# A change to a kernel

A Trainium2 kernel in raw Bass. Each change is traced through the code before it is run; then its result is given, and at the end why.

## The inputs

From the reference program:

~~~python
D_MODEL = 1024
BATCH = 1
SEQ = 512
DEPTH = 1
HEAD_DIM = 64
D_MIX = D_MODEL
D_MOBA = D_MIX // 2
D_RET = D_MIX - D_MOBA
N_HEADS_MOBA = D_MOBA // HEAD_DIM
N_HEADS_RET = D_RET // HEAD_DIM
N_PROJ = 3 * D_MOBA + 4 * D_RET
MOBA_BLOCK = 256
MOBA_TOPK = 3
Q_BLOCK = 128
RET_CHUNK = 256
REL_BUCKETS = 32
REL_MAX_DIST = 128
ROPE_BASE = 10000.0
D_FF = ((8 * D_MODEL // 3 + 255) // 256) * 256
CONV_WIDTH = 3
EPS = 1e-6
NEG = -1e30
kernel_name = 'hybrid_moba_retention_block'
_drawn_inputs = setup_inputs
def setup_inputs(seed: int = 0) -> dict:
    key = jax.random.key(seed)
    ks = jax.random.split(key, 12)
    L = DEPTH
    def nrm(k, shape, scale):
        return jax.random.normal(k, shape, jnp.float32) * scale
    return {
        'x': nrm(ks[0], (BATCH, SEQ, D_MODEL), 1.0),
        'norm_mix_pre': 1.0 + nrm(ks[1], (L, D_MODEL), 0.05),
        'w_in': nrm(ks[2], (L, D_MODEL, N_PROJ), D_MODEL ** -0.5),
        'rel_bias': nrm(ks[3], (REL_BUCKETS, N_HEADS_MOBA), 0.5),
        'w_out': nrm(ks[4], (L, D_MIX, D_MODEL), D_MIX ** -0.5),
        'norm_mix_post': 1.0 + nrm(ks[5], (L, D_MODEL), 0.05),
        'norm_ffn_pre': 1.0 + nrm(ks[6], (L, D_MODEL), 0.05),
        'w_up': nrm(ks[7], (L, D_MODEL, 2 * D_FF), D_MODEL ** -0.5),
        'conv_w': nrm(ks[8], (L, CONV_WIDTH, 2 * D_FF), CONV_WIDTH ** -0.5),
        'conv_b': nrm(ks[9], (L, 2 * D_FF), 0.02),
        'w_down': nrm(ks[10], (L, D_FF, D_MODEL), D_FF ** -0.5),
        'norm_ffn_post': 1.0 + nrm(ks[11], (L, D_MODEL), 0.05),
    }
def setup_inputs(seed=0):
    import zlib
    import numpy as np
    out = dict(_drawn_inputs(seed))
    spreads = {}
    factors = {'conv_b': 3.396}
    for name, (base, spread) in spreads.items():
        noise = np.random.default_rng([zlib.crc32(name.encode()), seed]).standard_normal(out[name].shape)
        drawn = base * np.exp(spread * noise) if base else spread * noise
        out[name] = __import__('jax').numpy.asarray(drawn.astype(out[name].dtype))
    for name, factor in factors.items():
        out[name] = (out[name] * factor).astype(out[name].dtype)
    return out
~~~

## The kernel

This version passes the check below. Parts that the changes do not touch are left out, as marked.

~~~python
import math
from contextlib import ExitStack
import concourse.bass as bass
import numpy as np
from concourse import mybir
F32 = mybir.dt.float32
F32R = mybir.dt.float32r
ALU = mybir.AluOpType
ACT = mybir.ActivationFunctionType
AX = mybir.AxisListType
P = 128
SEQ, D = 512, 1024
HD = 64
HEADS = 8
DMIX = HEADS * HD
PAIRS = HEADS // 2
DFF = 2816
FT = DFF // P
KT = D // P
ST = SEQ // P
EPS = 1e-6
# ... lines 22 to 24 left out
KA, QA, VA, KR, QR, VR, GR = range(7)
NU = 7
OUT0 = NU * PAIRS
UP0 = OUT0 + 2 * KT
DOWN0 = UP0 + 2 * FT
SWEEP = FT // 2
LAST_UNIT = DOWN0 + 2 * SWEEP
SLOTS = 4
def slot_of(n):
    if n < OUT0:
# ... lines 35 to 47 stand in the diff
    if POOL_FROM <= n < POOL_TO:
        return n + 1 - POOL_FROM
    return n + 1 if n < POOL_FROM else n + 1 - (POOL_TO - POOL_FROM)
def at_turn(f, n, i, per_turn):
    if isinstance(i, int):
        return f(n + i * per_turn)
    a, b = f(n + per_turn), f(n + 2 * per_turn)
    return (b - a) * i + (2 * a - b)
def window(dram, head, rows):
    return bass.AP(dram, head * VEC, [[1, P], [VEC, rows], [1, SEQ]])
def build(nc, x, norm_mix_pre, w_in, rel_bias, w_out, norm_mix_post, norm_ffn_pre, w_up,
          conv_w, conv_b, w_down, norm_ffn_post, rotary, decay, onehot, out):
    ctx = ExitStack()
    with ctx:
        def sb(name, shape, dt=F32):
            return ctx.enter_context(nc.sbuf_tensor(name, shape, dt))
        def sem(name):
            return ctx.enter_context(nc.semaphore(name))
# ... lines 66 to 71 left out
        ident = sb("ident", [P, P])
# ... lines 73 to 81 left out
        neghalf = sb("neghalf", [P, 8])
        sumsq = sb("sumsq", [P, 16])
        meansq = sb("meansq", [P, 16])
        rstd = sb("rstd", [P, 16])
        osum = sb("osum", [P, 2 * ST, 2])
        negmax = sb("negmax", [P, HEADS])
        rowsum = sb("rowsum", [P, HEADS])
        rowinv = sb("rowinv", [P, HEADS])
# ... lines 90 to 94 left out
        work = sb("work", [P, 11776])
        def part(at, n):
            return work[:, at:at + n]
# ... lines 98 to 103 stand in the diff
        gate = part(4608, 512)
        rotc, rots = part(5120, 512), part(5632, 512)
# ... lines 106 to 116 left out
        ojunk = part(6144, 512)
# ... lines 118 to 120 left out
        djunk = part(FT * SEQ, 512)
# ... lines 122 to 124 left out
        bank = [ctx.enter_context(nc.psum_tensor(f"bank{b}", [P, 512], F32)) for b in range(8)]
        UNIT_BANK = [0, 1, 0, 1, 0, 1, 7]
        S_BANK, T_BANK, YA_BANK, YR_BANK = (2, 3), (4, 5), 6, 7
        O_BANK = [(0, 1), (5, 6), (2, 3), (4, 7)]
        H_BANK = [(2, 3), (4, 5), (6, 7), (2, 3)] + O_BANK
        UP_BANK = [0, 1, 5, 6]
        DOWN_BANK = [(2, 3, 4, 7), (0, 1, 5, 6)]
        x_loaded = [sem(f"x_loaded{s}") for s in range(ST)]
        raw_loaded = [sem(f"raw_loaded{s}") for s in range(SLOTS)]
# ... lines 134 to 151 left out
        w_hi, w_lo, w_lo_pool, unit_done = sem("w_hi"), sem("w_lo"), sem("w_lo_pool"), sem("unit_done")
        def lo_sem(n):
            return w_lo_pool if POOL_FROM <= n < POOL_TO else w_lo
        evacuated = sem("evacuated")
        swapped, cos_done, sin_done, rotated = sem("swapped"), sem("cos_done"), sem("sin_done"), sem("rotated")
        gate_tanh, gate_sigmoid, gate_ready = sem("gate_tanh"), sem("gate_sigmoid"), sem("gate_ready")
        aq_double, rq_double = sem("aq_double"), sem("rq_double")
# ... lines 159 to 165 stand in the diff
        r_sum, r_neg, r_centered, r_sq = sem("r_sum"), sem("r_neg"), sem("r_centered"), sem("r_sq")
# ... lines 167 to 173 stand in the diff
        f_hi, f_lo = sem("f_hi"), sem("f_lo")
        down_rows, down_gained, down_added = sem("down_rows"), sem("down_gained"), sem("down_added")
# ... lines 176 to 179 left out
        w_down_v = w_down[0].rearrange("(k p) n -> p k n", p=P)
        bias_dram = nc.dram_tensor("bias_vectors", (HEADS, VEC), F32, kind="Internal")
        def width(t):
            return P * (t + 1)
# ... lines 184 to 188 left out
        def _(sp):
            def load_x(s):
                sp.dma_start(xs[:, s, :], x[0, s * P:(s + 1) * P, :]).then_inc(x_loaded[s], 16)
            def load(n, i, per_turn, source, k_major=True):
                c = slot_of(n)
                if not (isinstance(i, int) and freed_at(n + i * per_turn) == 0):
                    m = n if isinstance(i, int) else n + per_turn
                    last_unit = freed_at(m + (i * per_turn if isinstance(i, int) else 0)) - 1
                    sp.wait_ge(lo_sem(last_unit), at_turn(lambda k: lo_count(freed_at(k) - 1), n, i, per_turn))
                    if not isinstance(i, int):
                        sp.sem_inc(load_granted, 1)
                dst = raw[:, c, :]
                if k_major:
                    dst = dst.rearrange("p (k n) -> p k n", n=source.shape[-1])
                sp.dma_start(dst, source).then_inc(raw_loaded[c], 16)
            def load_turn(i, j0=0, j1=NU):
# ... lines 205 to 212 stand in the diff
            load_x(3)
            sp.wait_ge(const_set, 2)
            sp.dma_start(relb[0:BUCKETS, :], rel_bias).then_inc(relb_loaded, 16)
            sp.dma_start(oneh, onehot).then_inc(oneh_loaded, 16)
            sp.dma_start(convrows[:, 0:3, :], conv_w[0].rearrange("j (t p) -> t j p", p=P)).then_inc(taps_loaded, 16)
            sp.dma_start(convrows[:, 3, :], conv_b[0].rearrange("(t p) -> t p", p=P)).then_inc(cbias_loaded, 16)
            load_turn(0, 2, 4)
            sp.dma_start(rot[:], rotary).then_inc(rot_loaded, 16)
            sp.dma_start(gains[:, 1, :], norm_mix_post[0].partition_broadcast(P)).then_inc(gains1_loaded, 16)
            load_turn(0, 4, NU)
            with sp.Fori(1, PAIRS) as i:
                load_turn(i)
            for n in range(2 * KT):
                load(OUT0 + n, 0, 0, w_out_v[:, n % KT, :], k_major=False)
            with sp.Fori(0, SWEEP) as i:
                for j in range(4):
                    side, half = j % 2, j // 2
                    load(UP0 + j, i, 4, w_up_v[:, :, bass.ds(side * DFF + half * P + i * (2 * P), P)])
# ... lines 231 to 237 stand in the diff
            for s in range(ST):
                for half in range(2):
                    sp.wait_ge(down_added, 2 * s + half + 1)
                    sp.dma_start(out[0, s * P:(s + 1) * P, half * 512:half * 512 + 512],
                                 finished(s, half)).then_inc(out_stored, 16)
            sp.wait_ge(out_stored, 16 * 2 * ST)
        @block.gpsimd
        def _(pool):
            pool.memset(neghalf[:], -0.5).then_inc(const_set, 1)
# ... lines 247 to 249 left out
            pool.memset(ident[:], 0.0).then_inc(ident_set, 1)
            pool.wait_ge(ident_set, 1)
            pool.affine_select(out=ident[:], in_=ident[:], compare_op=ALU.not_equal, fill=1.0, base=0,
                               pattern=[[-1, P]], channel_multiplier=1).then_inc(ident_set, 1)
            pool.wait_ge(ident_set, 2)
            def row_rstd(t, src):
                nc.gpsimd.tensor_scalar(meansq[:, t:t + 1], src, 1.0 / D, EPS, ALU.mult, ALU.add).then_inc(ms_done, 1)
                pool.wait_ge(ms_done, t + 1)
# ... lines 258 to 269 stand in the diff
                pool.wait_ge(w_hi, n + 1)
                nc.gpsimd.tensor_tensor(ws[:, c, 1, :], raw[:, c, :], ws[:, c, 0, :].bitcast(F32),
                                        ALU.subtract).then_inc(w_lo_pool, 1)
            def x_rstd(s):
                pool.wait_ge(sq_done, s + 1)
                row_rstd(s, sumsq[:, s:s + 1])
            x_rstd(0)
            x_rstd(1)
            split_lo(0)
# ... lines 279 to 284 stand in the diff
            def group_rstd(k):
                pool.wait_ge(r_var, k + 1)
                nc.gpsimd.tensor_scalar(gms[:], gvar[:], 1.0 / HD, EPS, ALU.mult, ALU.add).then_inc(r_ms, 1)
                pool.wait_ge(r_ms, k + 1)
                nc.gpsimd.tensor_tensor(grstd[:], gms[:], neghalf[:], ALU.pow).then_inc(r_rstd, 1)
            def rotary_sum(i, side):
                pool.wait_ge(sin_done, 2 * i + side + 1)
                nc.gpsimd.tensor_tensor(rotc, rotc, rots, ALU.add).then_inc(rotated, 1)
            def double_keys(keys, hi, signal, i, last_lo):
                pool.wait_ge(hi, 2 * i + 1)
                pool.wait_ge(w_lo_pool, lo_count(last_lo))
                for h in range(2):
                    own, other = slice(HD * h, HD * h + HD), slice(HD * (1 - h), HD * (1 - h) + HD)
                    nc.gpsimd.tensor_copy(keys[other, h, :], keys[own, h, :]).then_inc(signal, 1)
                    pool.wait_ge(signal, 2 * i + h + 1)
            for i in range(PAIRS):
# ... lines 301 to 307 stand in the diff
                if i:
                    pool.wait_ge(r_decayed, 8 * i)
                pool.dma_start(dtab, window(decay.tensor, 2 * i, 2)).then_inc(dtab_loaded, 16)
                split_lo(NU * i + 5)
# ... lines 312 to 333 left out
        def _(pe):
# ... lines 335 to 337 left out
            def turn_rows(t):
                banks = H_BANK[t]
                pe.wait_ge(h_rows, t + 1)
                for half in range(2):
                    if t == 3:
                        pe.wait_ge(h_lo, 2)
                    for k in range(4):
                        c = (4 * half + k) * P
                        ins = nc.tensor.transpose(bank[banks[half]][:, k * P:(k + 1) * P],
                                                  hrow[:, t % 2, c:c + P], ident[:])
                    ins.then_inc(h_turned, 1)
            def column_unit(n, dst, m0, m1, part=slice(0, SEQ), finish=True):
                c = slot_of(n)
                for m in range(m0, m1):
                    k, p = divmod(m, 3)
                    cols = slice(k * P, (k + 1) * P)
                    ins = three(dst[:, part], ws[:, c, 0, cols], ws[:, c, 1, cols], hT[:, 0, k, part], hT[:, 1, k, part],
                                p, m == 0, m == 23)
                if m1 == 24 and finish:
                    ins.then_inc(unit_done, 1)
# ... lines 358 to 360 left out
            FRONT, BACK = slice(0, SEQ // 2), slice(SEQ // 2, SEQ)
# ... lines 362 to 378 left out
            def ret_values(k):
                pe.wait_ge(evacuated, 2 * k + 2)
                pe.wait_ge(a_probsT, 8 * k + 8)
                for t in range(ST):
                    ins = nc.tensor.transpose(bank[T_BANK[0]][:, t * P:(t + 1) * P], vR[:, t * P:(t + 1) * P], ident[:])
# ... lines 384 to 396 left out
            def ret_mix(k, u):
# ... lines 398 to 402 left out
                for mt in range(3 - nt, 4):
                    c = packed(mt) + nt * P - (SEQ - width(mt))
                    ins = nc.tensor.matmul(bank[YR_BANK][:, (2 * nt + h) * HD:(2 * nt + h + 1) * HD],
# ... lines 406 to 409 left out
            def ret_turn_out(k):
                pe.wait_ge(r_normed, 1 * k + 1)
                for t in range(ST):
                    ins = nc.tensor.transpose(bank[YR_BANK][:, t * P:(t + 1) * P],
                                              centered[:, t * P:(t + 1) * P], ident[:])
                ins.then_inc(r_turned, 1)
            def moba_values(i, first):
# ... lines 417 to 420 left out
                for t in range(ST):
                    ins = nc.tensor.transpose(bank[T_BANK[1]][:, t * P:(t + 1) * P], vA[:, t * P:(t + 1) * P], ident[:])
                ins.then_inc(vA_turned, 1)
            def moba_scores(i, u, first):
                h, qt = u // 4, u % 4
# ... lines 426 to 432 left out
                rows = slice(HD * h, HD * h + HD)
                dst, tile, wide = bank[S_BANK[u % 2]][:, 0:width(qt)], slice(qt * P, (qt + 1) * P), slice(SEQ - width(qt), SEQ)
                nc.tensor.matmul(dst, qsA[:, h, tile], ksA[:, h, wide], start=True, stop=False)
# ... lines 436 to 442 stand in the diff
                    pe.wait_ge(a_probsT, 8 * i + u - 1)
                for t in range(qt + 1):
# ... lines 445 to 459 stand in the diff
                    project(i, r // 3, 8 * (r % 3), 8 * (r % 3) + 8)
                    if not first:
# ... lines 462 to 467 left out
                for u in range(12):
# ... lines 469 to 476 left out
                        moba_mix(i, u - 3, first)
                    if u < 8:
# ... lines 479 to 484 stand in the diff
            warm(4)
            turn_rows(1)
            pe.wait_ge(h_lo, 4)
            pe.wait_ge(w_lo_pool, 1)
            column_unit(0, bank[0], 0, 24, FRONT, False)
            turn_rows(2)
# ... lines 491 to 495 left out
            for j in range(4):
                ins = nc.tensor.transpose(bank[4][:, j * 2 * FT:(j + 1) * 2 * FT], convrows[:, j, :],
                                          ident[0:2 * FT, 0:2 * FT])
            ins.then_inc(conv_turned, 1)
# ... lines 500 to 503 left out
            for b, lo, hi in ((5, 0, 512), (6, 512, VEC)):
                ins = nc.tensor.matmul(bank[b][0:HEADS, 0:hi - lo], relb[:], oneh[:, lo:hi], start=True, stop=True)
# ... lines 506 to 512 left out
            def out_rows(pass_, m0, m1):
                for m in range(m0, m1):
                    k, r = divmod(m, 12)
                    n = OUT0 + pass_ * KT + k
                    s, half, p = 2 * pass_ + r // 6, r // 3 % 2, r % 3
                    if r == 0:
                        pe.wait_ge(lo_sem(n), lo_count(n))
                        if pass_ == 0 and k < PAIRS:
                            pe.wait_ge(a_ylo, k + 1)
                        if pass_ == 0 and k >= PAIRS:
                            pe.wait_ge(r_ylo, k - PAIRS + 1)
                    rows = slice(s * P, (s + 1) * P)
                    c = slot_of(n)
                    ins = three(bank[O_BANK[s][half]][:], yT[:, 0, k, rows], yT[:, 1, k, rows],
                                ws[:, c, 0, half * 512:half * 512 + 512], ws[:, c, 1, half * 512:half * 512 + 512],
                                p, k == 0 and p == 0, k == KT - 1 and p == 2)
                    if r == 11:
                        ins.then_inc(unit_done, 1)
                    if r == 5 and k == KT - 1:
                        ins.then_inc(o_rows, 1)
# ... lines 533 to 535 left out
            for r in range(10):
                if r == 0:
                    ret_values(k)
                if r >= 2:
# ... lines 540 to 568 stand in the diff
            with pe.Fori(1, SWEEP) as i:
                for j in range(4):
                    pe.wait_ge(w_lo, 4 * i + lo_count(UP0 + j))
                    pe.wait_ge(tap0, 4 * i + (j - 3))
                    column_unit(UP0 + j, bank[UP_BANK[j]], 0, 24)
            def down_product(sweep, c, kk, s, start, stop):
                cols, rows = slice(kk * 512, kk * 512 + 512), slice(s * P, (s + 1) * P)
                for p in range(3):
                    ins = three(bank[DOWN_BANK[sweep][s]][:], yT[:, 0, 2 * c + kk, rows], yT[:, 1, 2 * c + kk, rows],
                                ws[:, c, 0, cols], ws[:, c, 1, cols], p, start and p == 0, stop and p == 2)
                return ins
            def down_unit(sweep, n0, q, i, start):
                pe.wait_ge(w_lo, 2 * i + lo_count(n0 + q))
                pe.wait_ge(f_lo, 4 * i + (2 * (n0 - DOWN0 + q) + 2))
                for kk in range(2):
                    for s in range(ST):
                        ins = down_product(sweep, slot_of(n0 + q), kk, s, start and kk == 0, False)
                ins.then_inc(unit_done, 1)
            for sweep in range(2):
                first = DOWN0 + sweep * SWEEP
# ... lines 589 to 595 stand in the diff
                    for q in range(2):
# ... lines 597 to 620 stand in the diff
            def h_evacuate(t):
                banks = H_BANK[t]
                s = t % ST
                for half in range(2):
                    act.wait_ge(h_turned, 2 * t + half + 1)
                    nc.scalar.activation(hT[:, 0, 4 * half:4 * half + 4, s * P:(s + 1) * P],
                                         bank[banks[half]][:].rearrange("p (k c) -> p k c", k=4),
                                         ACT.Copy).then_inc(h_hi, 1)
            def row_squares(t):
                if t:
                    act.wait_ge(sq_done, t)
                nc.scalar.activation(junk, xs[:, t % ST, :], ACT.Square, accum_out=sumsq[:, t:t + 1]).then_inc(sq_done, 1)
            def x_in(s):
                act.wait_ge(x_loaded[s], 16)
# ... lines 635 to 648 stand in the diff
            for b, lo, hi in ((5, 0, 512), (6, 512, VEC)):
                nc.scalar.activation(bvec[:, lo:hi], bank[b][0:HEADS, 0:hi - lo], ACT.Copy, scale=8.0).then_inc(bvec_ready, 1)
            def stack_hi(src, keys, queries, side, signal):
                for h in range(2):
                    own = slice(HD * h, HD * h + HD)
                    if side == 0:
                        ins = nc.scalar.activation(keys[own, h, ::-1], src[own, :], ACT.Copy)
                    else:
                        ins = nc.scalar.activation(queries[own, h, :], src[own, :], ACT.Copy)
                ins.then_inc(signal, 1)
            def evacuate(i, j, dst, first):
                act.wait_ge(unit_done, at_turn(lambda n: n + 1, j, i, NU))
                nc.scalar.activation(dst, bank[UNIT_BANK[j]][:], ACT.Copy).then_inc(evacuated, 1)
            def swap_halves(i, j, first):
                act.wait_ge(unit_done, at_turn(lambda n: n + 1, j, i, NU))
                if j == QR or not first:
                    act.wait_ge(rotated, 2 * i + (j - KR))
                for b in range(4):
                    src = 32 * (b ^ 1)
                    ins = nc.scalar.activation(rots[32 * b:32 * b + 32, :], bank[UNIT_BANK[j]][src:src + 32, :], ACT.Copy)
# ... lines 669 to 672 left out
            def moba_stack(i, side, first):
                act.wait_ge(unit_done, at_turn(lambda n: n + 1, KA + side, i, NU))
# ... lines 675 to 677 left out
            def ret_stack(i, side, first):
                act.wait_ge(rotated, 2 * i + side + 1)
# ... lines 680 to 682 left out
            def mixer_turn(i, first):
                for r in range(9):
# ... lines 685 to 688 left out
                                             ACT.Copy).then_inc(vR_ready, 1)
                    if r == 3:
# ... lines 691 to 697 stand in the diff
                        evacuate(i, VA, vA[:, ::-1], first)
                    if u == 1:
                        if not first:
                            act.wait_ge(a_pv, 8 * i)
                        act.wait_ge(vA_turned, 1 * i + 1)
                        nc.scalar.activation(vArow, bank[T_BANK[1]][:].rearrange("p (t c) -> p t c", t=ST),
                                             ACT.Copy).then_inc(vA_ready, 1)
                    if 2 <= u < 10:
                        v = u - 2
                        w = width(v % 4)
                        act.wait_ge(a_turned, 8 * i + v + 1)
                        if v >= 2:
                            act.wait_ge(a_pv, 8 * i + v - 1)
# ... lines 711 to 720 stand in the diff
                    if u == 3:
                        swap_halves(i, KR, first)
                    if u == 6:
                        swap_halves(i, QR, first)
# ... lines 725 to 732 left out
                        ret_stack(i, 0, first)
                    if u == 9:
# ... lines 735 to 741 stand in the diff
            mixer_turn(0, True)
            with act.Fori(1, PAIRS) as i:
# ... lines 744 to 751 left out
            nc.scalar.activation(squares, centered, ACT.Square).then_inc(r_sq, 1)
            split_hi(OUT0 + 8)
            act.wait_ge(r_gated, PAIRS)
            nc.scalar.activation(yT[:, 0, KT - 1, :], gated, ACT.Copy).then_inc(r_yhi, 1)
            split_hi(OUT0 + 9)
            def out_squares(s):
# ... lines 758 to 764 stand in the diff
                row_squares(ST + s)
            for k in range(KT):
                split_hi(OUT0 + KT + k + 2)
                if k == 0:
                    act.wait_ge(o_rows, 1)
                    out_squares(0)
                    act.wait_ge(unit_done, OUT0 + KT)
# ... lines 772 to 774 left out
                if k == 3:
                    x_squares(1)
                if k == 5:
                    h_evacuate(ST)
                if k == 7:
                    h_evacuate(ST + 1)
            act.wait_ge(o_rows, 2)
            out_squares(2)
# ... lines 783 to 791 stand in the diff
                t = 2 * i + ((FT if j % 2 else 0) + j // 2)
                dst = (cb if j % 2 else ca)[:, j // 2, :]
                act.wait_ge(unit_done, 4 * i + (UP0 + j + 1))
                if not first:
                    act.wait_ge(f_ready, 2 * i + (j // 2 - 1))
                def col(tap):
                    c = 2 * FT * tap + t
                    return conv[:, c:c + 1] if isinstance(c, int) else conv[:, bass.ds(c, 1)]
                nc.scalar.activation(dst, bank[UP_BANK[j]][:], ACT.Identity, scale=col(2), bias=col(3)).then_inc(tap2, 1)
                if j % 2:
                    act.wait_ge(tap0, 4 * i + j)
                    nc.scalar.activation(ca[:, j // 2, :], ca[:, j // 2, :], ACT.Gelu_apprx_tanh).then_inc(gelu_done, 1)
            def f_split_hi(n0, q, i):
                for kk in range(2):
                    k0 = 2 * ((n0 - DOWN0) % SWEEP + q) + kk
                    k = 4 * i + k0
                    src = fT[:, k, :] if isinstance(k, int) else fT[:, bass.ds(k, 1), :].rearrange("p o c -> p (o c)")
                    nc.scalar.activation(yT[:, 0, 2 * slot_of(n0 + q) + kk, :], src, ACT.Copy).then_inc(f_hi, 1)
            def down_squares(sweep):
# ... lines 811 to 822 stand in the diff
                if j >= 2:
                    split_hi(UP0 + 2 + j)
                up_post(0, j, True)
            with act.Fori(1, SWEEP - 1) as i:
                for j in range(4):
                    split_hi(UP0 + 2 + j, i, 4)
# ... lines 829 to 849 left out
        def _(dve):
            def f32(ap):
                return ap.bitcast(F32)
            def split_lo(n, i=0, per_turn=0):
                c = slot_of(n)
                dve.wait_ge(w_hi, at_turn(lambda m: m + 1, n, i, per_turn))
                nc.vector.tensor_tensor(ws[:, c, 1, :], raw[:, c, :], f32(ws[:, c, 0, :]), ALU.subtract).then_inc(w_lo, 1)
            def normed_rows(t):
                dve.wait_ge(rstd_done, t + 1)
                if t >= 2:
                    dve.wait_ge(h_turned, 2 * (t - 1))
                nc.vector.scalar_tensor_tensor(hrow[:, t % 2, :], xs[:, t % ST, :], rstd[:, t:t + 1],
                                               gains[:, 0, :], ALU.mult, ALU.mult).then_inc(h_rows, 1)
            def h_low(t):
                banks = H_BANK[t]
                s = t % ST
                for half in range(2):
                    dve.wait_ge(h_hi, 2 * t + half + 1)
                    cols = (slice(None), slice(4 * half, 4 * half + 4), slice(s * P, (s + 1) * P))
# ... lines 869 to 887 left out
            def stack_lo(src, keys, keys_lo, queries, side, signal):
                for h in range(2):
# ... lines 890 to 892 left out
                    else:
                        ins = nc.vector.tensor_tensor(queries[other, h, :], src[own, :], f32(queries[own, h, :]), ALU.subtract)
# ... lines 895 to 909 left out
            def grouped(ap):
                return ap.rearrange("p (g e) -> p g e", e=HD)
            def spread(ap):
                return ap.unsqueeze(2).to_broadcast([P, HEADS, HD])
# ... lines 914 to 921 left out
            def ret_variance(k):
                dve.wait_ge(r_sq, 1 * k + 1)
                nc.vector.tensor_reduce(gvar[:], grouped(squares), AX.X, ALU.add).then_inc(r_var, 1)
# ... lines 925 to 928 left out
            def ret_gate(k):
                dve.wait_ge(r_turned, 1 * k + 1)
                nc.vector.tensor_tensor(gated, bank[YR_BANK][:], gate, ALU.mult).then_inc(r_gated, 1)
# ... lines 932 to 938 left out
            def bias_and_max(i, u, first):
# ... lines 940 to 943 left out
                if u >= 3:
                    dve.wait_ge(a_turned, 8 * i + u - 2)
                if not first:
                    dve.sem_inc(bias_granted, 1)
# ... lines 948 to 960 stand in the diff
                nc.vector.tensor_tensor(rotc, bank[UNIT_BANK[j]][:], rot[:, 0, :], ALU.mult).then_inc(cos_done, 1)
                nc.vector.tensor_tensor(rots, rots, rot[:, 1, :], ALU.mult).then_inc(sin_done, 1)
            def mixer_turn(i, first):
                for r in range(9):
# ... lines 965 to 969 left out
                        moba_stack(i, 0)
# ... lines 971 to 978 stand in the diff
                        if u == 1:
                            ret_center(i - 1)
                        if u == 3:
                            ret_variance(i - 1)
# ... lines 983 to 985 left out
                            ret_gate(i - 1)
                        if u == 7:
                            ret_low(i - 1)
                    if u == 4:
                        rotate(i, KR)
                    if u == 6:
                        ret_stack(i, 0)
                    if u == 7:
# ... lines 994 to 999 stand in the diff
            with dve.Fori(1, PAIRS) as i:
# ... lines 1001 to 1003 left out
            for r in range(8):
                ret_decay(k, r)
                if r in (1, 3, 5, 6):
# ... lines 1007 to 1014 stand in the diff
            ret_low(k)
            split_lo(OUT0 + 9)
            def out_gain(s):
# ... lines 1018 to 1021 left out
                for half in range(2):
                    dve.wait_ge(o_sq, 2 * s + half + 1)
                    nc.vector.tensor_tensor(orow[:, s % 2, half * 512:half * 512 + 512], bank[O_BANK[s][half]][:],
                                            gains[:, 1, half * 512:half * 512 + 512], ALU.mult).then_inc(o_gained, 1)
            def out_residual(s):
                dve.wait_ge(o_rstd, s + 1)
                dve.wait_ge(o_gained, 2 * s + 2)
                for half in range(2):
                    cols = slice(half * 512, half * 512 + 512)
                    nc.vector.scalar_tensor_tensor(xs[:, s, cols], orow[:, s % 2, cols], rstd[:, 8 + s:9 + s],
                                                   xs[:, s, cols], ALU.mult, ALU.add).then_inc(x_added, 1)
            dve.wait_ge(gains2_loaded, 16)
            for k in range(KT):
# ... lines 1035 to 1043 left out
                if k == 4:
                    normed_rows(ST + 1)
# ... lines 1046 to 1049 left out
            out_gain(2)
            out_residual(2)
# ... lines 1052 to 1059 stand in the diff
            def up_post(i, j):
                t = 2 * i + ((FT if j % 2 else 0) + j // 2)
                c = (cb if j % 2 else ca)[:, j // 2, :]
                def col(tap):
                    a = 2 * FT * tap + t
                    return conv[:, a:a + 1] if isinstance(a, int) else conv[:, bass.ds(a, 1)]
                dve.wait_ge(tap2, 4 * i + (j + 1))
                nc.vector.scalar_tensor_tensor(c[:, 1:SEQ], bank[UP_BANK[j]][:, 0:SEQ - 1], col(1), c[:, 1:SEQ],
                                               ALU.mult, ALU.add).then_inc(tap1, 1)
                dve.wait_ge(tap1, 4 * i + (j + 1))
                nc.vector.scalar_tensor_tensor(c[:, 2:SEQ], bank[UP_BANK[j]][:, 0:SEQ - 2], col(0), c[:, 2:SEQ],
                                               ALU.mult, ALU.add).then_inc(tap0, 1)
# ... lines 1072 to 1078 left out
            def down_gain(half, s):
                dve.wait_ge(down_rows, ST * half + s + 1)
                if half == 0:
                    dve.wait_ge(o_sq, 2 * ST + s + 1)
                else:
                    dve.wait_ge(o_sq, 3 * ST + s + 1)
                nc.vector.tensor_tensor(finished(s, half), bank[DOWN_BANK[half][s]][:],
                                        gains[:, 1, half * 512:half * 512 + 512], ALU.mult).then_inc(down_gained, 1)
# ... lines 1087 to 1110 left out
            for sweep in range(2):
# ... lines 1112 to 1121 left out
                down_lo(first + SWEEP - 1, 0, 0)
            def down_residual(s):
                dve.wait_ge(o_rstd, ST + s + 1)
                dve.wait_ge(down_gained, ST + s + 1)
                for half in range(2):
# ... lines 1127 to 1136 stand in the diff
    ang = (np.arange(SEQ, dtype=np.float32)[None, :] * inv.astype(np.float32)[:, None]).astype(np.float64)
    cos = np.tile(np.cos(ang), (4, 1))
# ... lines 1139 to 1170 left out
~~~

## The check

Each version is built for the chip and then run in the instruction-level simulator with its race detector on. The run must end, and the outputs must be finite and agree with the reference within bounds. A version can fail by a data race, a semaphore race, a deadlock, NaN or inf, wrong values, a read of memory that it has not written, or a refusal by the build. The simulator fills memory that was never written with NaN and refuses most reads of bytes that still belong to an earlier tile.

## Change 1, to the kernel above

~~~diff
--- before.py
+++ after.py
@@ -35,13 +35,11 @@
         return n % NU % SLOTS
     if n < DOWN0:
         return (n - OUT0) % SLOTS
-    k = (n - DOWN0) % SWEEP
-    return 2 if k == SWEEP - 1 else k % 2
+    sweep, k = divmod(n - DOWN0, SWEEP)
+    return 2 if k == SWEEP - 1 else (0, 1, 3, 0)[2 * sweep + k % 2]
 def loads_of_slot(n):
     return sum(slot_of(m) == slot_of(n) for m in range(n + 1))
 def freed_at(n):
-    if n >= DOWN0 and (n - DOWN0) % SWEEP < SWEEP - 1:
-        return n - 1
     return max((m + 1 for m in range(n) if slot_of(m) == slot_of(n)), default=0)
 POOL_FROM, POOL_TO = 0, OUT0 + 2
 def lo_count(n):
@@ -98,6 +96,7 @@
         vA = part(0, 512)
         vArow = part(512, 512).rearrange("p (t c) -> p t c", t=ST)
         probs = part(1024, 1536).rearrange("p (r c) -> p r c", r=3)
+        attended = probs[:, 2, :]
         probsT = part(2560, 1024).rearrange("p (r c) -> p r c", r=2)
         vR = part(3584, 512)
         vRrow = part(4096, 512).rearrange("p (t c) -> p t c", t=ST)
@@ -159,7 +158,8 @@
         aq_hi, aq_lo, rq_hi, rq_lo = sem("aq_hi"), sem("aq_lo"), sem("rq_hi"), sem("rq_lo")
         vA_turned, vA_ready = sem("vA_turned"), sem("vA_ready")
         a_scores, a_biased, a_exp, a_inv = sem("a_scores"), sem("a_biased"), sem("a_exp"), sem("a_inv")
-        a_probs, a_turned, a_probsT, a_pv = sem("a_probs"), sem("a_turned"), sem("a_probsT"), sem("a_pv")
+        a_turned, a_probsT, a_pv = sem("a_turned"), sem("a_probsT"), sem("a_pv")
+        a_normed, a_out_turned = sem("a_normed"), sem("a_out_turned")
         a_yhi, a_ylo = sem("a_yhi"), sem("a_ylo")
         vR_turned, vR_ready = sem("vR_turned"), sem("vR_ready")
         r_scores, r_decayed, r_pv = sem("r_scores"), sem("r_decayed"), sem("r_pv")
@@ -167,7 +167,7 @@
         r_var, r_ms, r_rstd, r_normed = sem("r_var"), sem("r_ms"), sem("r_rstd"), sem("r_normed")
         r_turned, r_gated, r_yhi, r_ylo = sem("r_turned"), sem("r_gated"), sem("r_yhi"), sem("r_ylo")
         o_rows, o_gained = sem("o_rows"), sem("o_gained")
-        o_sq, o_sum, o_ms, o_rstd = sem("o_sq"), sem("o_sum"), sem("o_ms"), sem("o_rstd")
+        o_sq, o_ms, o_rstd = sem("o_sq"), sem("o_ms"), sem("o_rstd")
         x_added = sem("x_added")
         tap2, tap1, tap0 = sem("tap2"), sem("tap1"), sem("tap0")
         gelu_done, f_ready = sem("gelu_done"), sem("f_ready")
@@ -205,8 +205,8 @@
                 for j in range(j0, j1):
                     load(j, i, NU, w_in_v[:, :, bass.ds(GROUPS[j] * DMIX + i * P, P)])
             load_x(0)
+            load_x(1)
             sp.dma_start(gains[:, 0, :], norm_mix_pre[0].partition_broadcast(P)).then_inc(gains_loaded, 16)
-            load_x(1)
             load_turn(0, 0, 1)
             load_x(2)
             load_turn(0, 1, 2)
@@ -231,7 +231,9 @@
             for sweep in range(2):
                 cols = slice(sweep * 512, sweep * 512 + 512)
                 first = DOWN0 + sweep * SWEEP
-                with sp.Fori(0, SWEEP // 2) as i:
+                for q in range(2):
+                    load(first + q, 0, 2, w_down_v[:, 2 * q:2 * q + 2, cols])
+                with sp.Fori(1, SWEEP // 2) as i:
                     for q in range(2):
                         load(first + q, i, 2, w_down_v[:, bass.ds(2 * q + 4 * i, 2), cols])
                 load(first + SWEEP - 1, 0, 0, w_down_v[:, FT - 2:FT, cols])
@@ -258,12 +260,10 @@
                 nc.gpsimd.tensor_tensor(rstd[:, t:t + 1], meansq[:, t:t + 1], neghalf[:, 0:1], ALU.pow).then_inc(rstd_done, 1)
             def out_rstd(t):
                 pool.wait_ge(o_sq, 2 * t + 2 if t < ST else 2 * ST + ST + (t - ST) + 1)
-                nc.gpsimd.tensor_tensor(meansq[:, 8 + t:9 + t], osum[:, t, 0:1], osum[:, t, 1:2], ALU.add).then_inc(o_sum, 1)
-                pool.wait_ge(o_sum, t + 1)
-                nc.gpsimd.tensor_scalar(sumsq[:, 8 + t:9 + t], meansq[:, 8 + t:9 + t], 1.0 / D, EPS,
-                                        ALU.mult, ALU.add).then_inc(o_ms, 1)
+                nc.gpsimd.tensor_scalar(meansq[:, 8 + t:9 + t], osum[:, t, 0:1], osum[:, t, 1:2], EPS,
+                                        ALU.add, ALU.add).then_inc(o_ms, 1)
                 pool.wait_ge(o_ms, t + 1)
-                nc.gpsimd.tensor_tensor(rstd[:, 8 + t:9 + t], sumsq[:, 8 + t:9 + t], neghalf[:, 0:1],
+                nc.gpsimd.tensor_tensor(rstd[:, 8 + t:9 + t], meansq[:, 8 + t:9 + t], neghalf[:, 0:1],
                                         ALU.pow).then_inc(o_rstd, 1)
             def split_lo(n):
                 c = slot_of(n)
@@ -279,6 +279,7 @@
             x_rstd(2)
             split_lo(1)
             x_rstd(3)
+            split_lo(2)
             pool.wait_ge(bvec_ready, 2)
             pool.dma_start(bias_dram[:, :], bvec[:]).then_inc(bvec_stored, 16)
             pool.wait_ge(bvec_stored, 16)
@@ -301,7 +302,8 @@
                 if i:
                     pool.wait_ge(a_biased, 8 * i)
                 pool.dma_start(btab, window(bias_dram, 2 * i, 2)).then_inc(btab_loaded, 16)
-                split_lo(NU * i + 2)
+                if i:
+                    split_lo(NU * i + 2)
                 split_lo(NU * i + 3)
                 double_keys(ksA, aq_hi, aq_double, i, NU * i + 3)
                 split_lo(NU * i + 4)
@@ -436,7 +438,7 @@
                 nc.tensor.matmul(dst, qsA[rows, h, tile], klA[rows, wide], start=False, stop=True).then_inc(a_scores, 1)
             def moba_turn(i, u):
                 qt = u % 4
-                pe.wait_ge(a_probs, 8 * i + u + 1)
+                pe.wait_ge(a_exp, 8 * i + u + 1)
                 if u < 2:
                     pe.wait_ge(vA_ready, 1 * i + 1)
                 else:
@@ -445,15 +447,20 @@
                     ins = nc.tensor.transpose(bank[T_BANK[u % 2]][:, t * P:(t + 1) * P],
                                               probs[:, u % 3, t * P:(t + 1) * P], ident[:])
                 ins.then_inc(a_turned, 1)
+            def moba_turn_out(i):
+                pe.wait_ge(a_normed, 1 * i + 1)
+                for t in range(ST):
+                    ins = nc.tensor.transpose(bank[YA_BANK][:, t * P:(t + 1) * P], attended[:, t * P:(t + 1) * P], ident[:])
+                ins.then_inc(a_out_turned, 1)
             def moba_mix(i, u, first):
                 h, qt = u // 4, u % 4
                 if u == 0 and not first:
                     pe.wait_ge(a_ylo, 1 * i)
                 pe.wait_ge(a_probsT, 8 * i + u + 1)
                 for t in range(qt + 1):
-                    ins = nc.tensor.matmul(bank[YA_BANK][HD * h:HD * h + HD, qt * P:(qt + 1) * P],
-                                           vArow[:, 3 - qt + t, HD * h:HD * h + HD],
-                                           probsT[:, u % 2, t * P:(t + 1) * P], start=t == 0, stop=t == qt)
+                    ins = nc.tensor.matmul(bank[YA_BANK][:, (2 * qt + h) * HD:(2 * qt + h + 1) * HD],
+                                           probsT[:, u % 2, t * P:(t + 1) * P],
+                                           vArow[:, 3 - qt + t, HD * h:HD * h + HD], start=t == 0, stop=t == qt)
                 ins.then_inc(a_pv, 1)
             def mixer_turn(i, first):
                 for r in range(6 if first else 0, 9):
@@ -479,6 +486,7 @@
                         moba_scores(i, u, first)
                     if 2 <= u < 10:
                         moba_turn(i, u - 2)
+                moba_turn_out(i)
             pe.wait_ge(ident_set, 2)
             warm(12)
             turn_rows(0)
@@ -540,29 +548,33 @@
                     ret_mix(k, r - 2)
                 if r < 8:
                     ret_scores(k, r)
-                if r == 0:
+                if r == 1:
                     pe.wait_ge(a_ylo, PAIRS)
                 out_rows(0, 5 * r, 5 * r + 5)
-            out_rows(0, 50, 84)
+            out_rows(0, 50, 77)
             ret_turn_out(k)
-            out_rows(0, 84, 96)
+            out_rows(0, 77, 96)
             pe.wait_ge(r_gated, PAIRS)
             pe.wait_ge(r_decayed, 8 * PAIRS)
             pe.wait_ge(vR_ready, PAIRS)
-            for k in range(KT):
+            for k in range(KT - 2):
                 out_rows(1, 12 * k, 12 * k + 12)
                 if k == 4:
                     turn_rows(ST)
-                if k == 6:
-                    turn_rows(ST + 1)
+            a, b = 12 * (KT - 2), 12 * (KT - 1)
+            out_rows(1, a, a + 6)
+            turn_rows(ST + 1)
+            out_rows(1, b, b + 6)
+            out_rows(1, a + 6, a + 12)
+            out_rows(1, b + 6, b + 12)
             for j in range(4):
                 if j == 0:
                     pe.wait_ge(h_lo, 2 * ST + 4)
-                if j == 3:
-                    turn_rows(ST + 2)
                 pe.wait_ge(w_lo, lo_count(UP0 + j))
-                column_unit(UP0 + j, bank[UP_BANK[j]], 0, 24, FRONT, False)
-            turn_rows(ST + 3)
+                column_unit(UP0 + j, bank[UP_BANK[j]], 0, 12, FRONT)
+                if j >= 2:
+                    turn_rows(ST + j)
+                column_unit(UP0 + j, bank[UP_BANK[j]], 12, 24, FRONT, False)
             pe.wait_ge(h_lo, 4 * ST)
             for j in range(4):
                 column_unit(UP0 + j, bank[UP_BANK[j]], 0, 24, BACK)
@@ -589,7 +601,7 @@
                 if sweep == 0:
                     pe.wait_ge(h_lo, 4 * ST)
                 else:
-                    pe.wait_ge(tap0, 2 * 2 * FT // 2)
+                    pe.wait_ge(tap0, 2 * FT)
                 for q in range(2):
                     down_unit(sweep, first, q, 0, q == 0)
                 with pe.Fori(1, SWEEP // 2 - 1) as i:
@@ -597,24 +609,23 @@
                         down_unit(sweep, first, q, i, False)
                 down_unit(sweep, first, 0, SWEEP // 2 - 1, False)
                 n = first + SWEEP - 1
-                pe.wait_ge(w_lo, lo_count(n))
-                pe.wait_ge(f_lo, 2 * (n - DOWN0) + 2)
-                for s in range(ST):
+                for m, s in ((n - 1, 0), (n - 1, 1), (n, 0), (n, 1), (n - 1, 2), (n, 2), (n - 1, 3), (n, 3)):
+                    if s == 0:
+                        pe.wait_ge(w_lo, lo_count(m))
+                        pe.wait_ge(f_lo, 2 * (m - DOWN0) + 2)
                     for kk in range(2):
-                        ins = down_product(sweep, slot_of(n - 1), kk, s, False, False)
-                    if s == ST - 1:
+                        ins = down_product(sweep, slot_of(m), kk, s, False, m == n and kk == 1)
+                    if m == n:
+                        ins.then_inc(down_rows, 1)
+                    elif s == ST - 1:
                         ins.then_inc(unit_done, 1)
-                    for kk in range(2):
-                        ins = down_product(sweep, slot_of(n), kk, s, False, kk == 1)
-                    ins.then_inc(down_rows, 1)
                 pe.wait_ge(down_rows, ST * sweep + ST)
                 pe.sem_inc(unit_done, 1)
         @block.scalar
         def _(act):
             def split_hi(n, i=0, per_turn=0):
                 c = slot_of(n)
-                act.wait_ge(raw_loaded[c], at_turn(lambda m: 16 * loads_of_slot(m), n, i, per_turn)
-                            if n < DOWN0 else 16 * (i * 1) + 16 * loads_of_slot(n))
+                act.wait_ge(raw_loaded[c], at_turn(lambda m: 16 * loads_of_slot(m), n, i, per_turn))
                 if not (isinstance(i, int) and freed_at(n + i * per_turn) == 0):
                     act.wait_ge(unit_done, at_turn(freed_at, n, i, per_turn))
                 nc.scalar.activation(ws[:, c, 0, :], raw[:, c, :], ACT.Copy).then_inc(w_hi, 1)
@@ -635,14 +646,15 @@
                 row_squares(s)
             x_in(0)
             x_in(1)
+            split_hi(0)
             h_evacuate(0)
-            split_hi(0)
+            h_evacuate(1)
             x_in(2)
-            h_evacuate(1)
             split_hi(1)
             x_in(3)
             h_evacuate(2)
             h_evacuate(3)
+            split_hi(2)
             act.wait_ge(conv_turned, 1)
             nc.scalar.activation(conv[:], bank[4][:, 0:8 * FT], ACT.Copy).then_inc(conv_ready, 1)
             act.wait_ge(bvec_made, 1)
@@ -691,7 +703,7 @@
                         moba_stack(i, 0, first)
                     if r == 6:
                         moba_stack(i, 1, first)
-                    if r % 3 == 1:
+                    if r % 3 == 1 and not (r == 1 and first):
                         split_hi(r // 3 + 2, i, NU)
                 for u in range(12):
                     if u == 0:
@@ -711,10 +723,11 @@
                         nc.scalar.activation(probsT[:, v % 2, 0:w], bank[T_BANK[v % 2]][:, 0:w],
                                              ACT.Copy).then_inc(a_probsT, 1)
                     if u < 8:
-                        w = width(u % 4)
+                        w, g = width(u % 4), 2 * (u % 4) + u // 4
                         act.wait_ge(a_biased, 8 * i + u + 1)
                         nc.scalar.activation(probs[:, u % 3, 0:w], probs[:, u % 3, 0:w], ACT.Exp, scale=-1.0,
-                                             bias=negmax[:, u:u + 1], accum_out=rowsum[:, u:u + 1]).then_inc(a_exp, 1)
+                                             bias=negmax[:, u:u + 1],
+                                             accum_out=rowsum[:, g:g + 1]).then_inc(a_exp, 1)
                     if u == 2 and not first:
                         act.wait_ge(r_centered, 1 * i)
                         nc.scalar.activation(squares, centered, ACT.Square).then_inc(r_sq, 1)
@@ -735,7 +748,7 @@
                         ret_stack(i, 1, first)
                     if u % 3 == 1:
                         split_hi(u // 3 + 5, i, NU)
-                act.wait_ge(a_pv, 8 * i + 8)
+                act.wait_ge(a_out_turned, 1 * i + 1)
                 nc.scalar.activation(yT[:, 0, i, :] if isinstance(i, int)
                                      else yT[:, 0, bass.ds(i, 1), :].rearrange("p o c -> p (o c)"),
                                      bank[YA_BANK][:], ACT.Copy).then_inc(a_yhi, 1)
@@ -758,7 +771,7 @@
                 for half in range(2):
                     if s or half:
                         act.wait_ge(o_sq, 2 * s + half)
-                    nc.scalar.activation(ojunk, bank[O_BANK[s][half]][:], ACT.Square,
+                    nc.scalar.activation(ojunk, bank[O_BANK[s][half]][:], ACT.Square, scale=D ** -0.5,
                                          accum_out=osum[:, s, half:half + 1]).then_inc(o_sq, 1)
             def x_squares(s):
                 act.wait_ge(x_added, 2 * s + 2)
@@ -783,9 +796,9 @@
             split_hi(UP0 + 2)
             act.wait_ge(unit_done, UP0)
             out_squares(3)
+            x_squares(2)
             split_hi(UP0 + 3)
-            for s in (2, 3):
-                x_squares(s)
+            x_squares(3)
             for s in (2, 3):
                 h_evacuate(ST + s)
             def up_post(i, j, first):
@@ -811,12 +824,12 @@
                 for s in range(ST):
                     act.wait_ge(down_rows, ST * sweep + s + 1)
                     act.wait_ge(o_sq, 2 * ST + ST * sweep + s)
-                    nc.scalar.activation(djunk, bank[DOWN_BANK[sweep][s]][:], ACT.Square,
+                    nc.scalar.activation(djunk, bank[DOWN_BANK[sweep][s]][:], ACT.Square, scale=D ** -0.5,
                                          accum_out=osum[:, ST + s, sweep:sweep + 1]).then_inc(o_sq, 1)
             def down_hi(n0, q, i):
                 c = slot_of(n0 + q)
                 act.wait_ge(raw_loaded[c], 16 * i + 16 * loads_of_slot(n0 + q))
-                act.wait_ge(unit_done, 2 * i + freed_at(n0 + q))
+                act.wait_ge(unit_done, at_turn(freed_at, n0 + q, i, 2))
                 nc.scalar.activation(ws[:, c, 0, :], raw[:, c, :], ACT.Copy).then_inc(w_hi, 1)
                 f_split_hi(n0, q, i)
             for j in range(4):
@@ -948,13 +961,13 @@
                 nc.vector.tensor_tensor_reduce(out=probs[:, u % 3, 0:w], in0=bank[S_BANK[u % 2]][:, 0:w],
                                                in1=btab[:, h, 0:w], scale=-0.125, scalar=3.0e38, op0=ALU.add,
                                                op1=ALU.min, accum_out=negmax[:, u:u + 1]).then_inc(a_biased, 1)
-            def normalise(i, u):
-                w = width(u % 4)
-                dve.wait_ge(a_exp, 8 * i + u + 1)
-                nc.vector.reciprocal(rowinv[:, u:u + 1], rowsum[:, u:u + 1]).then_inc(a_inv, 1)
-                dve.wait_ge(a_inv, 8 * i + u + 1)
-                nc.vector.tensor_scalar(probs[:, u % 3, 0:w], probs[:, u % 3, 0:w], rowinv[:, u:u + 1], None,
-                                        ALU.mult).then_inc(a_probs, 1)
+            def normalise(i):
+                dve.wait_ge(a_exp, 8 * i + 8)
+                nc.vector.reciprocal(rowinv[:], rowsum[:]).then_inc(a_inv, 1)
+                dve.wait_ge(a_inv, 1 * i + 1)
+                dve.wait_ge(a_pv, 8 * i + 8)
+                nc.vector.tensor_tensor(grouped(attended), grouped(bank[YA_BANK][:]), spread(rowinv[:]),
+                                        ALU.mult).then_inc(a_normed, 1)
             def rotate(i, j):
                 side = j - KR
                 dve.wait_ge(swapped, 2 * i + side + 1)
@@ -971,8 +984,6 @@
                     if r == 6:
                         moba_stack(i, 1)
                 for u in range(12):
-                    if 1 <= u < 9:
-                        normalise(i, u - 1)
                     if u < 8:
                         bias_and_max(i, u, first)
                     if not first:
@@ -994,6 +1005,7 @@
                         rotate(i, QR)
                     if u == 9:
                         ret_stack(i, 1)
+                normalise(i)
                 dve.wait_ge(a_yhi, 1 * i + 1)
                 nc.vector.tensor_tensor(y_slice(1, i), bank[YA_BANK][:], f32(y_slice(0, i)), ALU.subtract).then_inc(a_ylo, 1)
             mixer_turn(0, True)
@@ -1007,8 +1019,8 @@
                     split_lo(OUT0 + 2 + (1, 3, 5, 6).index(r))
             split_lo(OUT0 + 6)
             ret_center(k)
+            ret_variance(k)
             split_lo(OUT0 + 7)
-            ret_variance(k)
             ret_norm(k)
             split_lo(OUT0 + 8)
             ret_gate(k)
@@ -1052,8 +1064,8 @@
             split_lo(UP0 + 2)
             out_gain(3)
             out_residual(3)
+            normed_rows(ST + 2)
             split_lo(UP0 + 3)
-            normed_rows(ST + 2)
             normed_rows(ST + 3)
             h_low(ST + 2)
             h_low(ST + 3)
@@ -1127,10 +1139,8 @@
                     nc.vector.scalar_tensor_tensor(finished(s, half), finished(s, half), rstd[:, 12 + s:13 + s],
                                                    xs[:, s, half * 512:half * 512 + 512],
                                                    ALU.mult, ALU.add).then_inc(down_added, 1)
-            down_gain(1, 0)
             for s in range(ST):
-                if s + 1 < ST:
-                    down_gain(1, s + 1)
+                down_gain(1, s)
                 down_residual(s)
 def rotary_table():
     inv = np.float32(10000.0) ** (-np.arange(0, HD, 2, dtype=np.float32) / np.float32(HD))
~~~

### Trace

1. Hunks in order.
- `slot_of`/`freed_at`: down units get slots from `(0, 1, 3, 0)[2 * sweep + k % 2]`, slot 2 for the last; `freed_at` is now general.
- `attended = probs[:, 2, :]`; semaphores `a_normed`, `a_out_turned` come, `a_probs`, `o_sum` go.
- SP: `load_x(1)` moves ahead of gains; first down pair is peeled.
- Pool: `out_rstd` fused; `split_lo(2)` moves to the preamble.
- PE: `moba_turn` waits `a_exp`; `moba_mix` swaps operands; `moba_turn_out` added; `a_ylo` wait moves to r == 1; `ret_turn_out` at 77; pass 1 tail and up-front reordered; down tail reordered.
- ACT: generic raw wait; preamble order; `rowsum` column g; `a_out_turned` wait; `scale=D ** -0.5`; `x_squares(2)` earlier; `down_hi` uses `at_turn`.
- DVE: `normalise` once per turn; `ret_variance`, `normed_rows(ST + 2)` earlier; `down_gain` unpipelined.

2. Slots. OUT0=28, UP0=44, DOWN0=88, SWEEP=11. Units 84..87 hold slots 0..3. Sweep 0: 88→0, 89→1, 90→0, ..., 97→1, 98→2. Sweep 1: 99→3, 100→0, 101→3, ..., 108→0, 109→2. `freed_at`: 88→85, 89→86, 90→89, 98→87, 99→88, 100→97, 101→100, 102→101, 109→99. Each names the true last user of that slot.

3. Are register forms exact? `down_hi` at n=99: f(101)=100, f(103)=102, so i=1 gives 100 and i=4 gives 106=freed_at(107). For n=100: i=1 gives 101. Extrapolating to i=0 would give 98 and 99, later than needed but met by units 97 and 98 of sweep 0. Raw counts: one load per slot per turn in both sweeps, so `16 * i + 16 * loads_of_slot(n0 + q)` holds. The loads wait on the lo of unit `freed_at - 1`: 84 for n=88, 87 for n=99, 96 for n=100; all precede in ACT and DVE order. The peeled source has shape [128, 2, 512], filling 1024 columns.

4. yT slots 6, 7 (slot 3) in sweep 1: the last earlier reader is `out_rows`, complete before unit_done reaches UP0. In sweep 0 the down products read slots 0..2 only. Nothing collides.

5. Down tail, sweep 0, n=98: order (97,0),(97,1),(98,0),(98,1),(97,2),(98,2),(97,3),(98,3). `down_rows` fires for s=0,1,2,3 in that order; `unit_done` for 97 at s=3, then `sem_inc` after the `down_rows` wait for 98. Waits happen at s == 0 of each unit, so (98,2) is covered. Stop is on m == n, kk == 1, the last product in each bank. `2 * FT` equals the old 44.

6. Attention layout. `moba_mix` output is probsTᵀ·vArow: 128 queries by 64 columns at (2·qt+h)·64, i.e. columns 0..511 over 8 units. The turn-out transposes columns t·128..t·128+127, which are heads 0 and 1 of tile t, into bank 6 columns t·128: partition = 64h+d, column = query. That is what the old product wrote, so yT is unchanged in meaning. The row sums are written at g = 2·(u%4)+u//4, the same group index that `spread(rowinv[:])` broadcasts.

7. Do the starts in bank 6 spoil each other? The Trainium skill's PSUM page says a first matmul clears written bits for the whole bank and quadrants, not data. Each u runs its qt+1 matmuls without another group in bank 6 between, so earlier groups keep finished data. Safe.

8. Is `attended` free? Slot 2 serves u=2 and u=5. `normalise` waits `a_pv` 8i+8, which follows `a_probsT`, which follows every `a_turned`. It is next written by `bias_and_max` at u=2 of turn i+1; DVE has by then passed `a_yhi` i+1, which ACT raises after `a_out_turned`. Closed by that wait. `rowsum`: Exp of turn i+1 waits `a_biased`, issued by DVE after its `a_inv` wait. Bank 6: DVE read → `a_normed` → transposes → `a_out_turned` → ACT copy → `a_yhi` → DVE read → `a_ylo`, which the next turn's u == 0 mix awaits.

9. Can the end of a turn lock? PE finishes all eight mixes before `moba_turn_out`; DVE's `normalise` follows its u loop and needs only `a_exp` and `a_pv`. ACT's split at u=10 (unit 7i+8) precedes its `a_out_turned` wait and needs unit 7i+5, which PE's schedule places earlier. No ring.

10. Moved `a_ylo` wait: at r=0 `out_rows(0, 0, 5)` touches s=0 only, banks 0 and 1 (half 0,0,0,1,1). Bank 6 first appears at m=9, inside r=1. Do banks 0 and 1 still have a reader? VR is covered by `evacuated` 2k+2. Query rotation reads bank 0 on DVE; `ret_scores(k, 0)` comes before and consumes the rotated queries, but its waits are in left-out lines. Operands that depend on the rotation make such a wait necessary for the passing kernel as well, since `a_ylo` was previously waited on after `ret_scores` at r == 0 too. This stays a small risk.

11. `ret_turn_out` at 77: k=7 starts at m=84 and waits `r_ylo` 4, still after it. DVE `split_lo(OUT0 + 7)` now follows `ret_variance`; ACT's `r_sq` needs `r_centered`, which precedes. PE's 50..76 needs lo only up to OUT0+6, done before `ret_center`.

12. Pass 1 tail: a=72, b=84. `o_rows` fires at b+5, with s=2 complete; `unit_done` follows for k=6, then k=7. ACT's `split_hi` of 44 and 45 needs 41 and 42, reached before. `turn_rows(ST + 1)` writes banks 5, 6, whose readers finished before `h_rows` 6.

13. Up front: j=2 computes m 0..11 into bank 5, transposes into (2, 3), resumes; j=3 uses bank 6 and (4, 7). Bank data and bits are untouched by the transposes. `normed_rows(ST + 2)` needs `x_squares(2)`, now before `split_hi(UP0 + 3)`, and follows `out_residual(3)`; `split_lo(UP0 + 3)` still precedes `normed_rows(ST + 3)`. PE needs them in the same order.

14. Preamble: w_hi runs 0,1,2 then 3 (r=4), 4, 5..8, then 9 at i=1. Pool runs 0,1,2,3.. likewise. `split_hi(2)` follows `h_evacuate(3)`, whose `x_rstd(3)` precedes Pool's `split_lo(2)`. SP's load of unit 2 has no slot wait. Free.

15. Output norm: Square with scale D^-0.5 yields x²/D; osum0+osum1+EPS gives mean plus EPS, formerly sum/D+EPS. Both scaled sites match the one reader. The scalar operand is a [128, 1] fp32 SBUF column on Pool; no PSUM. The Trainium skill does not state Pool's scalar rules beyond that.

16. `down_gain(1, s)` then `down_residual(s)`: the waits `o_sq` 3·ST+s+1 and `o_rstd` ST+s+1 do not depend on a later gain.

17. No fault stands. The riskiest new access is the write of `attended` over a probs slot, closed by `dve.wait_ge(a_pv, 8 * i + 8)` before and `dve.wait_ge(a_yhi, 1 * i + 1)` after. The remaining doubt lies in the left-out waits of `ret_scores` and in the Pool scalar form. The forecast is a pass.

Verdict before the run: it passes the check (chance of passing: 84 in 100).

### Result

The version failed with a data race.

~~~text
RaceCondition: Single-core race (core 0)
WRITE(work) without proper synchronization with prior op READ(work) which is DVE instruction #33, but this WRITE is only synchronized with DVE instructions through #32.
Prior Instruction I-3237 : DVE TensorTensor wait:S[rq_hi]>=1 out=[dt.float32r@klR_set+511:[[512, 64], [-1, 512]]] in=[dt.float32@work_set+5120:[[11776, 64], [1, 512]], dt.float32@ksR_set+511:[[1024, 64], [-1, 512]]] op=AluOpType.subtract 
Current Instruction I-3243 : DVE TensorTensor wait:S[swapped]>=2 out=[dt.float32@work_set+5120:[[11776, 128], [1, 512]]] in=[dt.float32@bank0_set:[[512, 128], [1, 512]], dt.float32@rot_set:[[1024, 128], [1, 512]]] op=AluOpType.mult  update:S[cos_done]++1
~~~

## Trying a fix

The current write I-3243 is `rotate(0, QR)` filling `rotc` (work column 5120) with `swapped >= 2` met. The prior read, I-3237, DVE #33, is the h = 0 subtract of `ret_stack(0, 0)` into klR. ACT runs `swap_halves(i, QR, first)` after its Exp at u == 6, which waits for `a_biased` 7. That covers DVE only through `bias_and_max(0, 6)`, evidently #32; `ret_stack(i, 0)` follows it. Previously `normalise(i, 6)` ran at u == 7 and waited for its own `a_inv`, covering the read. Deleting the per-u `normalise(i, u - 1)` removed that wait. A repair can make the query rotation wait for a DVE completion after `ret_stack(i, 0)`. `bias_and_max(i, 7)` supplies one, `a_biased` 8i + 8, through printed names. The key rotation is already covered by `a_biased` 8i + 4.

~~~diff
--- before.py
+++ after.py
@@ -972,4 +972,6 @@
                 side = j - KR
                 dve.wait_ge(swapped, 2 * i + side + 1)
+                if side == 1:
+                    dve.wait_ge(a_biased, 8 * i + 8)
                 nc.vector.tensor_tensor(rotc, bank[UNIT_BANK[j]][:], rot[:, 0, :], ALU.mult).then_inc(cos_done, 1)
                 nc.vector.tensor_tensor(rots, rots, rot[:, 1, :], ALU.mult).then_inc(sin_done, 1)
~~~

At u == 7 `bias_and_max(i, 7)` is issued after both halves of `ret_stack(i, 0)` and before `rotate(i, QR)`, so its eighth increment covers #33 and is already in the queue: no ring, and the next increment comes after the wait. The count holds in every turn. The main risk is a left-out DVE or PE access that also leaned on `a_inv` or `a_probs`; the printed reuses of probs, rowsum and rowinv have other waits. Chance of passing: 83 in 100.

The patched version passed the check.

The run confirms that the ordering added before the query rotation removes the race and uncovers no second fault. The patched version was not run on a chip. It is a cure: the new wait follows both halves of `ret_stack(i, 0)`. It also holds `rotate(i, QR)` until `bias_and_max(i, 7)` is complete, one DVE instruction later than the read needs. The change itself is kept whole.

## Why change 1 failed

The rule, from the message: program order on DVE does not count as completion, so bytes that an earlier DVE instruction reads may be overwritten only after a wait that covers it or an explicit drain. Before the change the self-wait inside `normalise` gave that cover. A chip's fate is not settled: the Trainium skill's measurement is of a stale same-engine read after write, removed by one intervening op, and this is a write after read.

The trace in hindsight. Step 1 noted "`normalise` once per turn", and steps 8 and 9 then examined the new once-per-turn call. No step listed what the deleted `if 1 <= u < 9: normalise(i, u - 1)` had ordered besides the softmax.

The printed lines showed the pair: DVE calls `ret_stack(i, 0)` at u == 6 and `rotate(i, QR)` at u == 7, and `rotate` waits on `swapped` alone before writing `rotc`. ACT's QR swap itself waits on `unit_done` and `rotated`, neither of which follows the low-part subtract.

Step 10 looked at the query rotation as a reader of bank 0, not as a writer of `rotc`. Step 17 is false where it says "No fault stands". It named the `attended` write as the riskiest access and rested its remaining doubt on `ret_scores` and the Pool scalar form, neither of which the result touches. The patched version leaves both as they were.

To carry over. When a change deletes a block that held a wait, list the later accesses that the wait ordered, on its own engine and on engines that it signals. For each pair of accesses to the same bytes of which at least one is a write, check that some other wait still covers the earlier one.
